# A change to a kernel

A Trainium2 kernel in raw Bass. Each change is traced through the code before it is run; then its result is given, and at the end why.

## The inputs

From the reference program:

~~~python
D_MODEL = 1024
BATCH = 1
SEQ = 1024
DEPTH = 1
SSM_WIDTH = D_MODEL // 2
SSM_GROUP = 16
SSM_GROUPS = SSM_WIDTH // SSM_GROUP
SSM_STATE = 64
N_HEADS = 8
HEAD_DIM = 64
ATTN_WIDTH = N_HEADS * HEAD_DIM
KV_DIM = HEAD_DIM
IDX_HEADS = 4
IDX_DIM = 64
INDEX_TOPK = 256
Q_BLOCK = 128
N_BRANCH = 2
D_FF = -(-8 * D_MODEL // (3 * 256)) * 256
RMS_EPS = 1e-6
DT_MIN = 1e-3
DT_MAX = 1e-1
IN_SIZES = (SSM_WIDTH, ATTN_WIDTH, KV_DIM, KV_DIM, IDX_HEADS * IDX_DIM, IDX_DIM, IDX_HEADS, N_BRANCH * D_MODEL)
IN_COLS = sum(IN_SIZES)
IN_SPLITS = tuple(int(s) for s in np.cumsum(IN_SIZES)[:-1])
DEPTH_2 = 2
SSD_HEAD_DIM = 64
SSD_WIDTH = D_MODEL
SSD_HEADS = SSD_WIDTH // SSD_HEAD_DIM
SSD_GROUPS = 4
SSD_STATE = 128
SSD_CONV = 4
SSD_CHUNK = 128
SSD_CONV_CH = SSD_WIDTH + 2 * SSD_GROUPS * SSD_STATE
DA_QK_DIM = 64
DA_V_DIM = 128
DA_HEADS = D_MODEL // DA_V_DIM
DA_QK_WIDTH = DA_HEADS * 2 * DA_QK_DIM
DA_WIDTH = DA_HEADS * DA_V_DIM
REL_BUCKETS = 32
REL_MAX_DIST = 128
def setup_inputs(seed=0):
    out = dict(first_inputs(seed))
    for name, value in second_inputs(seed + 1).items():
        if name != "x":
            out[name + "_2"] = value
    return out
def setup_inputs(seed=0):
    import zlib
    import numpy as np
    out = dict(_drawn_inputs(seed))
    spreads = {}
    factors = {'norm1_g': 3.127,
     'A_re': 8.0,
     'B_re': 3.105,
     'B_im': 3.172,
     'C_re': 3.15,
     'C_im': 3.205,
     'b_glu': 8.0,
     'q_norm_g': 8.0,
     'k_norm_g': 8.0,
     'idx_k_norm_g': 6.019}
    for name, (base, spread) in spreads.items():
        noise = np.random.default_rng([zlib.crc32(name.encode()), seed]).standard_normal(out[name].shape)
        drawn = base * np.exp(spread * noise) if base else spread * noise
        out[name] = __import__('jax').numpy.asarray(drawn.astype(out[name].dtype))
    for name, factor in factors.items():
        out[name] = (out[name] * factor).astype(out[name].dtype)
    return out
~~~

## The kernel

This version passes the check below. Parts that the changes do not touch are left out, as marked.

~~~python
from contextlib import ExitStack
import numpy as np
import concourse.bass as bass
from concourse import mybir
from concourse.alu_op_type import AluOpType as ALU
F32 = mybir.dt.float32
F32R = mybir.dt.float32r
U32 = mybir.dt.uint32
ACT = mybir.ActivationFunctionType
AX = mybir.AxisListType
P = 128
L = 1024
D = 1024
TT = L // P
KD = D // P
NC = 512
EPS = 1e-6
DMA = 16
HUGE = 1e30
class Place:
# ... lines 21 to 43 left out
        for first, end in runs:
            eng.sem_clear(range(first, end))
        self.cleared, Place.left = self.cleared + Place.left, []
    def sb(self, name, shape, dt=F32, side="left"):
        return self.ctx.enter_context(self.nc.sbuf_tensor(f"{self.tag}_{name}", shape, dt, side=side))
    def ps(self, name, shape, dt=F32):
        return self.ctx.enter_context(self.nc.psum_tensor(f"{self.tag}_{name}", shape, dt))
# ... lines 51 to 56 left out
class Link:
# ... lines 58 to 70 left out
    def end(self, turns):
# ... lines 72 to 111 left out
        at = 0
# ... lines 113 to 173 left out
        self.sa, self.sw = begun.sa + self.more_sa, begun.sw + self.more_sw
# ... lines 175 to 212 left out
def input_norm(nc, tag, x, g, XT, ident, pre, ss):
    with Place(nc, tag) as pl:
# ... lines 215 to 233 left out
        with nc.Block(no_gpsimd_drain=True) as block:
# ... lines 235 to 244 left out
            def _(act):
# ... lines 246 to 248 left out
                def upper(p, k):
                    act.wait_ge(turned, p * KD + k + 1)
                    act.activation(XT[:, 0, k, p * NC:(p + 1) * NC], pT[:, k, :], ACT.Copy,
                                   scale=gc[:, k:k + 1]).then_inc(hi, 1)
# ... lines 253 to 312 left out
S_J = S_GROUPS // 2
# ... lines 314 to 316 left out
S_E, S_CP = 2 * S_J * S_C, 2 * S_J * (S_T + 1) * S_CH
# ... lines 318 to 332 left out
        self.at = {n: self.small[:, i, :] for i, n in enumerate(names)}
# ... lines 334 to 356 left out
def first_projection(nc, tag, XT, segments, pre, ss, kept):
# ... lines 358 to 364 left out
    at, PW, cB, CP, Wn, E = ss.at, ss.PW, ss.cB, ss.CP, ss.Wn, ss.E
# ... lines 366 to 368 left out
    with Place(nc, tag) as pl:
# ... lines 370 to 378 left out
        moved = pl.sem("group_moved")
# ... lines 380 to 559 left out
def reduce_tokens(nc, tag, AT, W, res, out, g, begun, turns=None, XT=None, pre=None, after=()):
# ... lines 561 to 563 left out
    NS = 3
    final = XT is None
    F0 = begun.n
    with Place(nc, tag) as pl:
        a, w = begun.a, begun.w
        sa, sw = begun.sa + begun.spare_sa, begun.sw + begun.spare_sw
        sa = sa + [pl.sb(f"sa{i}", [P, 2, NC], F32R) for i in range(len(sa), NS)]
        sw = sw + [pl.sb(f"sw{i}", [P, 2, D], F32R) for i in range(len(sw), NS)]
# ... lines 572 to 608 left out
        with nc.Block(no_gpsimd_drain=True) as block:
# ... lines 610 to 661 left out
            def _(act):
# ... lines 663 to 670 left out
                def upper(p, k):
                    act.wait_ge(turned, p * KD + k + 1)
                    act.activation(XT[:, 0, k, p * NC:(p + 1) * NC], pT[:, k, :], ACT.Copy,
                                   scale=gc[:, k:k + 1]).then_inc(hi, 1)
# ... lines 675 to 704 left out
            def _(dve):
# ... lines 706 to 722 left out
                def scale(t):
# ... lines 724 to 799 left out
def reduce_tokens_seven(nc, tag, AT, W, res, out, g, begun, turns, X7, W_next):
# ... lines 801 to 803 left out
    NS = 3
    F0 = begun.n
    with Place(nc, tag) as pl:
        a, w = begun.a, begun.w
        sa, sw = X7.sa, X7.sw
# ... lines 809 to 852 left out
        with nc.Block(no_gpsimd_drain=True) as block:
# ... lines 854 to 902 left out
            def _(act):
# ... lines 904 to 911 left out
                def move_early(k):
                    act.wait_ge(turned, k + 1)
                    act.activation(feature(0, k), tokens(pT[:, k, :]), ACT.Copy, scale=gc[:, k:k + 1])
                    act.activation(X7.moving(("B11", "B21")[k // KH], 0, k % KH), pT[:, k, :], ACT.Copy,
                                   scale=gc[:, k:k + 1]).then_inc(early, 1)
# ... lines 917 to 1042 left out
    at = {key: i for i, key in enumerate(order)}
# ... lines 1044 to 1258 left out
def merge_branches(nc, tag, ysT, yaT, Ws, Wa, gT, mT, begun):
    KS = 4
    G = 2 * KD
    with Place(nc, tag) as pl:
# ... lines 1263 to 1273 left out
        first = pl.sem("first_branch_summed")
# ... lines 1275 to 1352 left out
A_H, A_D = 8, 64
I_H = 4
# ... lines 1355 to 1360 left out
def sparse_prepare(nc, tag, p1, gains, F, V, wi, ident, ss, kept):
# ... lines 1362 to 1364 left out
    with Place(nc, tag) as pl:
# ... lines 1366 to 1386 left out
        moved = pl.sem("scan_group_moved")
        out_st = [pl.sem(f"scan_stored{b}") for b in range(B)]
        with nc.Block(no_gpsimd_drain=True) as block:
# ... lines 1390 to 1420 left out
            def _(pool):
# ... lines 1422 to 1426 left out
                for t in range(TT):
# ... lines 1428 to 1431 left out
                    for q0, n, c in ((0, A_H, 0), (A_H, 1, K0 - Q0), (A_H + 1, 1, KI0 - Q0)):
                        v = row[:, s, c:c + n * A_D].rearrange("p (h d) -> p h d", d=A_D)
                        last = pool.tensor_tensor(sq[:, s, q0:q0 + n, :], v, v, ALU.mult)
                    last.then_inc(squared, 1)
            @block.scalar
            def _(act):
# ... lines 1438 to 1446 left out
                for t in range(TT):
# ... lines 1448 to 1454 left out
                    act.activation(wi[:, t:t + 1, :], row[:, s, WI0 - Q0:R].unsqueeze(1), ACT.Copy,
                                   scale=I_H ** -0.5 * A_D ** -0.5).then_inc(copied, 1)
# ... lines 1457 to 1464 left out
            def _(dve):
                link = Link(dve, chain)
                for t in range(TT):
# ... lines 1468 to 1477 left out
                    for q0, n, c, o in ((0, A_H, 0, 0), (A_H, 1, K0 - Q0, 4), (A_H, 1, K0 - Q0, 4.5),
                                        (A_H + 1, 1, KI0 - Q0, 7), (A_H + 1, 1, KI0 - Q0, 7.5)):
                        dst = xs[:, s, :, :].rearrange("p a b -> p (a b)")[:, int(o * P):int(o * P) + n * A_D]
                        last = dve.tensor_tensor(dst.rearrange("p (h d) -> p h d", d=A_D),
# ... lines 1482 to 1490 left out
            def _(pe):
# ... lines 1492 to 1505 left out
                for t in range(TT):
# ... lines 1507 to 1509 left out
                    for k in range(8):
                        last = pe.transpose(pT[:, t % 2, k, :], xs[:, t % 2, k, :], ident[:, :])
# ... lines 1512 to 1523 left out
def masks_and_gates(nc, tag, F, wi, M, XT, Wg, gT, constants):
# ... lines 1525 to 1528 left out
    NB = len(blocks)
    ON_ACT = (NB - 2, NB - 1)
# ... lines 1531 to 1538 left out
    with Place(nc, tag) as pl:
# ... lines 1540 to 1571 left out
        moved = pl.sem("group_moved")
# ... lines 1573 to 1581 left out
        with nc.Block(no_gpsimd_drain=True) as block:
# ... lines 1583 to 1623 left out
            def _(act):
# ... lines 1625 to 1645 left out
                def mask(j):
                    b, _, upto = tail(j)
                    act.wait_ge(chosen, j + 1)
                    act.activation(M[:, mask_at(blocks[b]):mask_at(blocks[b]) + width[b]], upto, ACT.Copy,
                                   scale=HUGE, bias=-HUGE).then_inc(masked, 1)
# ... lines 1651 to 1663 left out
            def _(dve):
# ... lines 1665 to 1704 left out
                last = slice(ON_ACT[0], NB)
# ... lines 1706 to 1761 left out
def attend_and_scan(nc, tag, F, V, M, ident, yT, p1, prm, kept, ysT):
# ... lines 1763 to 1775 left out
    with Place(nc, tag) as pl:
        X = pl.sb("X", [P, 2, 2, L], F32R)
        K = pl.sb("K", [P, 2, L], F32R)
        S = pl.sb("S", [P, 3, L])
        E = pl.sb("E", [P, 2, L])
# ... lines 1781 to 1786 left out
        pE = pl.ps("pE", [P, TT, P])
        pO = pl.ps("pO", [P, 2, P])
# ... lines 1789 to 1803 left out
        CP = s_wide[:, :].rearrange("p (j a n) -> p a j n", a=2, n=P)
# ... lines 1805 to 1814 left out
        moved = pl.sem("exp_moved")
# ... lines 1816 to 1839 left out
        gate = pl.sem("mix_gates_ready")
        gated = pl.sem("mix_gated")
        s_st = pl.sem("scan_output_stored")
        with nc.Block(no_gpsimd_drain=True) as block:
            @block.sync
            def _(sp):
                sp.dma_start(uc, p1[:, 0:S_W].rearrange("(c s) f -> c s f", s=S_T)).then_inc(uc_ld, DMA)
                sp.dma_start(WT, kept["WT"].rearrange("p (a j n) -> p a j n", a=2, n=P)).then_inc(wt_ld, DMA)
                sp.dma_start(s_wide[:, :], kept["E"]).then_inc(e_ld, DMA)
                sp.dma_start(m8, kept["m8"]).then_inc(m8_ld, DMA)
# ... lines 1850 to 1852 left out
                for s in range(S_T):
                    sp.dma_start(MTa[s * S_CH:(s + 1) * S_CH, :, s * S_CH:P],
                                 kept["K"][:, 0:S_GROUPS // 2, 0:P - s * S_CH]).then_inc(mta_ld, DMA)
                sp.wait_ge(zeroed, 2)
                for s in range(S_T):
                    for a in range(2):
                        g = S_GROUPS // 2 + a * S_GROUPS // 4
                        sp.dma_start(MTb[s * S_CH:(s + 1) * S_CH, a, :, s * S_CH:P],
                                     kept["K"][:, g:g + S_GROUPS // 4, 0:P - s * S_CH]).then_inc(mtb_ld, DMA)
# ... lines 1862 to 1904 left out
            def _(pe):
# ... lines 1906 to 1919 left out
                def turn(n):
                    qb, a = n % N // 2, n % 2
                    pe.wait_ge(expd, n + 1)
                    if n:
                        pe.wait_ge(moved, n)
# ... lines 1925 to 1927 left out
                def values(q):
                    qb = q % TT
                    pe.wait_ge(moved, 2 * q + 2)
                    if q:
                        pe.wait_ge(o_out, q)
                    for c in range(qb + 1):
                        mm = pe.matmul(pO[:, :, :].rearrange("p a n -> p (a n)"), V[:, c, :],
                                       ET[:, q % 2, c, :, :].rearrange("p a n -> p (a n)"), start=c == 0, stop=c == qb)
                    mm.then_inc(summed, 1)
# ... lines 1937 to 2018 left out
            def _(dve):
# ... lines 2020 to 2036 left out
                def scan_states():
# ... lines 2038 to 2040 left out
                    for part in range(2):
# ... lines 2042 to 2087 left out
                        dve.sem_inc(scanned, 1)
# ... lines 2089 to 2100 left out
                def gate_output(i):
                    n, h = i // 2, i % 2
                    dve.wait_ge(gate, i + 1)
# ... lines 2104 to 2139 left out
            def _(act):
                def upper_queries(h, cols=slice(0, L)):
# ... lines 2142 to 2144 left out
                    for rows in (slice(0, A_D), slice(A_D, P)):
                        last = act.activation(X[rows, h % 2, 1, cols], F[A_D:P, h, cols], ACT.Copy)
                    last.then_inc(x_hi, 1)
                def exps(n):
# ... lines 2149 to 2153 left out
                    act.activation(E[:, a, 0:wide], S[:, n % 3, 0:wide], ACT.Exp, scale=-1.0, bias=least[:, n % 4, :]).then_inc(expd, 1)
                def move(n):
# ... lines 2156 to 2159 left out
                    act.activation(ET[:, q % 2, 0:qb + 1, a, :], pE[:, 0:qb + 1, :], ACT.Copy).then_inc(moved, 1)
                def keep(q):
# ... lines 2162 to 2167 left out
                    for a in range(2):
                        act.activation(part[a * A_D:(a + 1) * A_D, q % 2, :], pO[A_D:P, a, :], ACT.Copy)
                        last = act.activation(yo[a * A_D:(a + 1) * A_D, qb * P:(qb + 1) * P], pO[0:A_D, a, :], ACT.Copy)
                    last.then_inc(o_out, 1)
# ... lines 2172 to 2195 left out
                for n in range(ITEMS):
# ... lines 2197 to 2211 left out
                    if n == SIGMOID_AT:
                        for i in range(8):
                            act.wait_ge(mix_moved, i + 1)
                            act.activation(mix[:, i, :], mix[:, i, :], ACT.Sigmoid).then_inc(gate, 1)
# ... lines 2216 to 2222 left out
D_H, D_QK, D_V = 8, 64, 128
# ... lines 2224 to 2232 left out
def even_inputs(nc, tag, XT, pre, rest, Wx, Wqk, qkT, Wdt, cw, cb, ident, bcT, xbt, rel_bias, one_hot, skew, far, lam, lam_src, mixer):
# ... lines 2234 to 2244 left out
    at = {key: i for i, key in enumerate(order)}
    R = 5
    FEATURES = X2 // P
    with Place(nc, tag) as pl:
# ... lines 2249 to 2280 left out
        bank = pl.ps("bank", [P, 8, NC])
# ... lines 2282 to 2290 left out
        moved = pl.sem("group_moved")
# ... lines 2292 to 2299 left out
        kept = pl.sem("tokens_moved")
# ... lines 2301 to 2354 left out
        with nc.Block(no_gpsimd_drain=True) as block:
# ... lines 2356 to 2380 left out
            def _(pe):
# ... lines 2382 to 2387 left out
                def turn_steps():
                    pe.wait_ge(dt_mv, 1)
                    pe.wait_ge(row_mv, D_H)
# ... lines 2391 to 2399 left out
                def turn(q):
                    pe.wait_ge(gated, q + 1)
                    if q:
                        pe.wait_ge(kept, q)
# ... lines 2404 to 2406 left out
                for i in range(NA):
# ... lines 2408 to 2410 left out
                    if i >= B:
                        pe.wait_ge(moved, i - B + 1)
# ... lines 2413 to 2424 left out
                for i, (name, c) in enumerate(order):
                    bx, by, bz = banks(c)
                    pe.wait_ge(op_lo, i + 1)
                    if name == "P1" and c == 1:
                        pe.wait_ge(moved, NA)
# ... lines 2430 to 2435 left out
                    if name == "P5":
                        if c == 0:
                            pe.wait_ge(moved, NA)
# ... lines 2439 to 2460 left out
            def _(act):
# ... lines 2462 to 2486 left out
                def gate(q):
                    act.wait_ge(conved, q + 1)
                    act.activation(y[:, q % 2, :], y[:, q % 2, :], ACT.Silu).then_inc(gated, 1)
                def keep(q):
# ... lines 2491 to 2493 left out
                    act.activation(t[:, q % 2, :, :], pT, ACT.Copy).then_inc(kept, 1)
# ... lines 2495 to 2504 left out
                for i in range(NA):
# ... lines 2506 to 2508 left out
                    act.activation(stage[:, i % B, :], bank[:, i % B, :], chunks[i // G][2]).then_inc(moved, 1)
# ... lines 2510 to 2581 left out
            def _(dve):
# ... lines 2583 to 2591 left out
                def put_together():
                    dve.wait_ge(row_mv, D_H)
                    for b in range(B):
                        dve.wait_ge(bias_st[b], D_H // B * DMA)
# ... lines 2596 to 2601 left out
                    dve.sem_inc(whole, 1)
# ... lines 2603 to 2645 left out
                dve.tensor_copy(wide[:, :, :], tab[:, :].unsqueeze(2).to_broadcast([BUCKETS + 1, D_H, P])).then_inc(wided, 1)
# ... lines 2647 to 2714 left out
            def _(pool):
# ... lines 2716 to 2735 left out
                def store_tokens(q):
                    m = tile_of(q)
                    pool.wait_ge(kept, q + 1)
# ... lines 2739 to 2746 left out
                def bias_row(h):
                    pool.wait_ge(row_mv, h + 1)
                    pool.dma_start(skew.rearrange("(p h m) -> p h m", h=D_H, m=SKEW)[:, h, :],
                                   bias_stage[:, h % B, 0:SKEW]).then_inc(bias_st[h % B], DMA)
                for i in range(NA):
                    W, dst, func, col = chunks[i // G]
                    g = i % G
                    pool.wait_ge(moved, i + 1)
                    pool.dma_start(dst[g * P:(g + 1) * P, col:col + NC], stage[:, i % B, :]).then_inc(out_st[i % B], DMA)
                    if 1 <= i <= D_H // 2:
# ... lines 2757 to 2777 left out
                for b in range(B):
                    pool.wait_ge(out_st[b], NA // B * DMA)
                    pool.wait_ge(part_st[b], (NP - CONVED) * 2 * DMA)
                    pool.wait_ge(bias_st[b], D_H // B * DMA)
# ... lines 2782 to 2784 left out
class MixerStart:
# ... lines 2786 to 2819 left out
    def logarithms(self, act):
# ... lines 2821 to 2823 left out
        act.activation(self.work[1], self.work[1], ACT.Exp, scale=-1.0).then_inc(self.exps, 1)
# ... lines 2825 to 2855 left out
class AttentionStart:
    def __init__(self, nc, tag, qkT, vg, skew):
        self.qkT, self.vg, self.skew = qkT, vg, skew
        self.place = pl = Place(nc, tag).__enter__()
        self.near = pl.sb("near", [P, D_H, NEAR], side="right")
        self.X = pl.sb("X", [P, 2, 6, L], F32R, side="right")
        self.VG = [pl.sb("VG0", [P, 2, TT, D_V], side="right")]
# ... lines 2863 to 2866 left out
    def load_near(self, sp):
        n = D_H * SKEW - 1
        ahead = self.skew[P - 1:P - 1 + P * n].rearrange("(p n) -> p n", n=n)
        for h in range(D_H):
# ... lines 2871 to 2889 left out
def ssd_mixer(nc, tag, mixer, attention, xbt, bcT, z, norm_w, ident, yT):
# ... lines 2891 to 2893 left out
    with Place(nc, tag) as pl:
        NS = 3
        X = pl.sb("X", [P, NS, XB2])
# ... lines 2897 to 2906 left out
        YT = pl.sb("YT", [P, 2, KD, P])
# ... lines 2908 to 2948 left out
        with nc.Block(no_gpsimd_drain=True) as block:
            @block.sync
            def _(sp):
# ... lines 2952 to 2967 left out
                def store(c):
                    sp.wait_ge(ev, 2 * c + 2)
                    sp.dma_start(yT[:, c * P:(c + 1) * P].rearrange("(k p) l -> p k l", p=P), YT[:, c % 2, :, :]).then_inc(out_st[c % 2], DMA)
# ... lines 2971 to 2996 left out
            def _(pool):
# ... lines 2998 to 3005 left out
                pool.tensor_copy(unit[:, :], ident[:, :]).then_inc(rounded, 1)
# ... lines 3007 to 3025 left out
            def _(pe):
# ... lines 3027 to 3068 left out
                def turn(c, h):
# ... lines 3070 to 3072 left out
                    for k in range(4):
                        mm = pe.transpose(pT[:, k, :], Y[:, c % 2, (4 * h + k) * P:(4 * h + k + 1) * P], ident[:, :])
# ... lines 3075 to 3097 left out
            def _(act):
# ... lines 3099 to 3114 left out
                def move(c, h):
# ... lines 3116 to 3118 left out
                    act.activation(YT[:, c % 2, 4 * h:4 * h + 4, :], pT[:, :, :], ACT.Copy).then_inc(ev, 1)
# ... lines 3120 to 3139 left out
            def _(dve):
# ... lines 3141 to 3152 left out
                def gate(c):
                    dve.wait_ge(y1, c + 1)
                    dve.wait_ge(z_ld[c % NS], (c // NS + 1) * DMA)
                    dve.tensor_tensor(Y[:, c % 2, :], Y[:, c % 2, :], Z[:, c % NS, :], ALU.mult).then_inc(y2, 1)
# ... lines 3157 to 3167 left out
                for c in range(NCH):
# ... lines 3169 to 3172 left out
                    if c:
                        gate(c - 1)
# ... lines 3175 to 3191 left out
                gate(NCH - 1)
                mean(NCH - 1)
                norm(NCH - 1)
def bucket_one_hot():
    rel = 2 * P - 1 - np.arange(SKEW)
    n = np.maximum(rel, 0)
    exact = BUCKETS // 2
    large = exact + (np.log(np.maximum(n, 1).astype(np.float32) / exact) / np.log(MAX_DIST / exact)
                     * (BUCKETS - exact)).astype(np.int32)
# ... lines 3201 to 3207 stand in the diff
        near, X, VG = start.near, start.X, start.VG
        VG.append(pl.sb("VG1", [P, 2, TT, D_V]))
        near_ld, x_ld, v_ld, g_ld = start.near_ld, start.x_ld, start.v_ld, start.g_ld
        B = pl.sb("B", [P, 2, L])
        S = pl.sb("S", [P, 2, 2, L])
        E = pl.sb("E", [P, 2, 2, L])
# ... lines 3214 to 3216 left out
        O = pl.sb("O", [P, 2, TT, D_V])
        junk = pl.sb("junk", [P, 2, D_V])
        hs = pl.sb("hs", [P, 2, 4, TT])
        YT = pl.sb("YT", [P, TT, P])
        sw = pl.sb("sw", [P, 1])
# ... lines 3222 to 3227 stand in the diff
        logits_done = pl.sem("head_logits_ready")
        passed = pl.sem("passed")
        passed_pool = pl.sem("passed_pool")
        dots = pl.sem("logits_ready")
# ... lines 3232 to 3236 left out
        moved = pl.sem("moved")
        summed = pl.sem("values_summed")
        kept = pl.sem("output_kept")
        sqd = pl.sem("output_squared")
# ... lines 3241 to 3243 left out
        hn = pl.sem("head_normed")
        gat = pl.sem("head_gated")
        h_tr = pl.sem("head_transposed")
        h_mv = pl.sem("head_moved")
# ... lines 3248 to 3251 left out
        def heads(eng, body):
            for h in range(D_H):
                body(h, h % 2, h // 2, h == 0, h == D_H - 1)
        with nc.Block(no_gpsimd_drain=True) as block:
            @block.sync
            def _(sp):
                sp.dma_start(sw[:, :], subln.rearrange("(p o) -> p o", o=1), allow_slow_non_contiguous=True).then_inc(w_ld, DMA)
                start.load_values(sp, 1)
                start.load_gates(sp, 1)
                for h in range(2, D_H):
                    sp.wait_ge(summed, (h - 1) * TT + 2)
                    start.load_values(sp, h)
                    sp.wait_ge(gat, h + 1)
                    start.load_gates(sp, h)
                begun.load(sp)
            @block.gpsimd
            def _(pool):
# ... lines 3269 to 3275 stand in the diff
                        pool.sem_inc(yt_free, 1)
                pool.memset(flip[:, :], 0.0).then_inc(zeroed, 1)
                pool.wait_ge(zeroed, 1)
                pool.affine_select(out=flip[:, :], in_=flip[:, :], compare_op=ALU.not_equal, fill=1.0,
                                   base=1 - P, pattern=[[1, P]], channel_multiplier=1).then_inc(flipped, 1)
                pool.wait_ge(flipped, 1)
                for h in range(D_H):
                    if h + 2 < D_H:
                        pool.wait_ge(logits_done, h + 1)
                        start.load_parts(pool, h + 2)
                    store(h)
            @block.tensor
# ... lines 3288 to 3294 stand in the diff
                    for a in range(2):
                        n = h * N + 2 * qb + a
                        pe.wait_ge(masked, n + 1)
                        for c in range(0, (qb + 1) * P, NC):
                            k = min(NC, (qb + 1) * P - c)
                            for part in range(2):
                                mm = pe.matmul(pS[:, a, c // NC, 0:k], X[:, s, a, qb * P:(qb + 1) * P],
                                               X[:, s, 2 + 2 * part + a, c:c + k], start=part == 0, stop=part == 1)
                        mm.then_inc(dots, 1)
                    if qb == TT - 1:
                        pe.wait_ge(dots, (h + 1) * N)
                        pe.sem_inc(logits_done, 1)
                def values(h, s, r, qb):
                    m = h * TT + qb
                    if qb == 0:
                        pe.wait_ge(v_ld[s], (r + 1) * DMA)
                    pe.wait_ge(moved, m + 2)
                    pe.wait_ge(kept, m + 1)
                    for c in range(qb + 1):
                        mm = pe.matmul(pO[:, qb % 2, 0:D_V], ET[:, qb % 2, c, :], VG[s][:, 0, c, :],
                                       start=c == 0, stop=c == qb)
                    mm.then_inc(summed, 1)
                def turn(h, qb):
# ... lines 3318 to 3335 stand in the diff
                        logits(h, s, 0)
                        logits(h, s, 1)
                    for k in range(TT):
                        if k + 2 < TT:
                            logits(h, s, k + 2)
                        elif not last:
                            logits(h + 1, 1 - s, k + 2 - TT)
                        if k > 0:
                            values(h, s, r, k - 1)
                        elif not first:
                            values(h - 1, 1 - s, r if s else r - 1, TT - 1)
                        if k in TURN_STEPS and not first:
                            turn_head(h - 1, 1 - s, TURN_STEPS.index(k))
# ... lines 3349 to 3356 stand in the diff
                dve.sem_inc(comb, 2)
                dve.sem_inc(gat, 2)
# ... lines 3359 to 3365 stand in the diff
                    w, m = (qb + 1) * P, h * TT + qb
                    v = mx[:, qb % 4, :, :]
                    if qb == 0:
                        dve.wait_ge(b_in, 2 * (h + 1))
                    for a in range(2):
                        dve.wait_ge(dots, 2 * m + a + 1)
                        dve.wait_ge(expd, 2 * m + a + 1)
                        dve.sem_inc(passed, 1)
# ... lines 3374 to 3387 left out
                def mean(h, s):
                    dve.wait_ge(sqd, (h + 1) * TT + 2)
                    dve.tensor_scalar(hs[:, s, 1, :], hs[:, s, 0, :], 1.0 / D_V, EPS, ALU.mult, ALU.add).then_inc(hm, 1)
                def norm(h, s):
# ... lines 3392 to 3398 stand in the diff
                    if first:
                        bias(h, s, 0)
                    for k in range(TT):
                        if k + 1 < TT:
# ... lines 3403 to 3421 stand in the diff
                act.sem_inc(moved, 1)
                act.sem_inc(sqd, 2)
                act.sem_inc(kept, 2)
                act.sem_inc(h_mv, 1)
                act.wait_ge(sw_in, 1)
                def keep(h, s, qb):
# ... lines 3428 to 3434 stand in the diff
                        act.wait_ge(masked, 2 + (h - 1) * N)
                    act.activation(B[:, s, 0:L - NEAR].unsqueeze(1),
                                   far[:, h:h + 1].unsqueeze(2).to_broadcast([P, 1, L - NEAR]), ACT.Copy).then_inc(b_in, 1)
                    act.activation(B[:, s, L - NEAR:L].unsqueeze(1), near[:, h:h + 1, :], ACT.Copy).then_inc(b_in, 1)
                def exps(h, qb):
                    m, w = h * TT + qb, (qb + 1) * P
                    act.wait_ge(comb, m + 1)
                    for a in range(2):
                        act.wait_ge(masked, 2 * m + a + 3)
                        act.activation(E[:, qb % 2, a, 0:w], S[:, qb % 2, a, 0:w], ACT.Exp, scale=-1.0, bias=mx[:, qb % 4, a, 0:1],
                                       accum_out=mx[:, qb % 4, a, 2:3]).then_inc(expd, 1)
                def move(h, qb):
# ... lines 3447 to 3449 left out
                    act.activation(ET[:, qb % 2, 0:qb + 1, :], pE[:, 0:qb + 1, :], ACT.Copy).then_inc(moved, 1)
                def squares(h, s, qb):
                    m = h * TT + qb
                    act.wait_ge(kept, m + 3)
                    act.wait_ge(sqd, m + 1)
                    act.activation(junk[:, qb % 2, :], O[:, s, qb, :], ACT.Square, accum_out=hs[:, s, 0, qb:qb + 1]).then_inc(sqd, 1)
                def root(h, s):
# ... lines 3457 to 3467 stand in the diff
                        set_bias(h, s)
                        exps(h, 0)
                    for k in range(TT):
                        if k + 1 < TT:
                            exps(h, k + 1)
                        elif not last:
                            exps(h + 1, 0)
                        if k in TURN_STEPS and not first:
                            move_head(h - 1, TURN_STEPS.index(k))
                        move(h, k)
                        if k > 0:
                            keep(h, s, k - 1)
                            squares(h, s, k - 1)
                        elif not first:
                            keep(h - 1, 1 - s, TT - 1)
# ... lines 3483 to 3489 stand in the diff
                heads(act, body)
# ... lines 3491 to 3498 stand in the diff
LEVELS = 7
HALVES = [P >> (i + 1) for i in range(LEVELS)]
SUBS = LEVELS + 2
# ... lines 3502 to 3512 left out
def odd_recurrence(nc, tag, XT, W, lower, masks, norm_w, ident, yT, pre, begun, KE):
    C = TT
# ... lines 3515 to 3535 left out
    for n in range(-1, R_H + 2):
        A, B, Cs, Pn = kind(n)
        for half in range(2):
            if Cs:
                turns["O", n - 2, half] = len(turns)
# ... lines 3541 to 3543 left out
    with Place(nc, tag) as pl:
# ... lines 3545 to 3551 left out
        F = pl.sb("F", [P, 3, L])
# ... lines 3553 to 3561 left out
        O = pl.sb("O", [P, 2, C, R_D])
        junk = pl.sb("junk", [P, 2, R_D])
        hs = pl.sb("hs", [P, 2, 4, C])
        YT = pl.sb("YT", [P, C, P])
# ... lines 3566 to 3568 left out
        pO = pl.ps("pO", [P, 2, NC])
        pS = pO[:, :, 2 * R_D:3 * R_D]
# ... lines 3571 to 3579 left out
        moved = pl.sem("group_moved")
# ... lines 3581 to 3589 left out
        at = pl.sem("weights_taken")
# ... lines 3591 to 3598 left out
        sqd = pl.sem("output_squared")
# ... lines 3600 to 3602 left out
        hn = pl.sem("head_normed")
# ... lines 3604 to 3622 left out
        with nc.Block(no_gpsimd_drain=True) as block:
            @block.sync
            def _(sp):
# ... lines 3626 to 3639 left out
                def step(n, j):
# ... lines 3641 to 3644 left out
                    if Cs and j == 6:
                        sp.wait_ge(tm, turns["O", n - 2, 1] + 1)
                        sp.dma_start(yT[(n - 2) * P:(n - 1) * P, :], YT[:, :, :].rearrange("p c t -> p (c t)")
                                     ).then_inc(out_st, DMA)
                        if n < R_H + 1:
                            sp.wait_ge(out_st, (n - 1) * DMA)
                            sp.sem_inc(yt_free, 1)
# ... lines 3652 to 3657 left out
            def _(pe):
                def group(g):
# ... lines 3660 to 3663 left out
                    if g >= 2:
                        pe.wait_ge(moved, g - 1)
# ... lines 3666 to 3675 left out
                def turn(key, of):
# ... lines 3677 to 3679 left out
                    for c in range(4):
                        mm = pe.transpose(pK[:, c, :], of(4 * key[2] + c), ident[:, :])
                    mm.then_inc(tr, 1)
                def step(n, j):
# ... lines 3684 to 3708 left out
                    if B:
                        i = m * C + j
                        if j == 0:
                            pe.wait_ge(moved, 4 * ig_chunk(m) + 4)
# ... lines 3713 to 3715 left out
                        if i >= 2:
                            pe.wait_ge(sqd, i - 1)
# ... lines 3718 to 3720 left out
                        mm = pe.matmul(pO[:, j % 2, 0:R_D], AT[:, sb, j, :], V[:, sb, j, :], start=True, stop=j == 0)
                        if j:
                            pe.wait_ge(su, m * (C - 1) + j)
                            mm = pe.matmul(pO[:, j % 2, 0:R_D], F[:, m % 3, j * P:(j + 1) * P], ST[:, :], start=False, stop=True)
                        mm.then_inc(ch, 1)
                    if Cs and j in (3, 4):
                        pe.wait_ge(hg, n - 1)
                        turn(("O", n - 2, j - 3), lambda c: O[:, s, c, :])
# ... lines 3729 to 3733 left out
            def _(dve):
# ... lines 3735 to 3765 left out
                def step(n, j):
                    A, B, Cs, Pn = kind(n)
                    m, s, sb = n - 1, n % 2, 1 - n % 2
                    if Cs and j == 0:
                        dve.wait_ge(sqd, (n - 1) * C)
# ... lines 3771 to 3774 left out
                        dve.tensor_tensor(O[:, s, :, :], O[:, s, :, :], hs[:, s, 3, :].unsqueeze(2).to_broadcast([P, C, R_D]),
                                          ALU.mult).then_inc(hn, 1)
# ... lines 3777 to 3793 left out
                    if A and j < LEVELS:
                        h = HALVES[j]
                        dve.wait_ge(es, n * LEVELS + j + 1)
                        for e in range(2):
                            for w, x, u in ((1, Q, 1 - e), (0, KK, e)):
                                d = factors(n, j, w)[:, :, :, u, :]
                                last = dve.tensor_tensor(d, sides(x[:, s, :], h)[:, :, e, :, u, :], d, ALU.mult)
                        last.then_inc(qk, 1)
# ... lines 3802 to 3805 left out
                    if B:
# ... lines 3807 to 3814 left out
                        if j == 0 and m >= 2:
                            dve.wait_ge(tr, turns["O", m - 2, 1] + 1)
                        dve.tensor_copy(O[:, sb, j, :], pO[:, j % 2, 0:R_D]).then_inc(om, 1)
# ... lines 3818 to 3823 left out
            def _(act):
# ... lines 3825 to 3827 left out
                def evict(g):
# ... lines 3829 to 3831 left out
                    if what == 0:
# ... lines 3833 to 3839 left out
                        act.activation(dst, acc[:, g % 2, :], ACT.Copy).then_inc(moved, 1)
                    else:
# ... lines 3842 to 3846 left out
                        act.activation(G[:, h % 2, 2 * q:2 * q + 2, :], a[:, :, R_D:CW], ACT.Copy).then_inc(moved, 1)
                def move(key, dst):
                    k = turns[key]
                    act.wait_ge(tr, k + 1)
                    if key[0] == "O":
                        act.activation(dst[:, 0::2, :], pK[:, 0::2, :], ACT.Copy, scale=nw[:, :])
                        act.activation(dst[:, 1::2, ::-1], pK[:, 1::2, :], ACT.Copy, scale=nw[:, :]).then_inc(tm, 1)
                    else:
                        act.activation(dst, pK[:, :, :], ACT.Copy).then_inc(tm, 1)
                def step(n, j):
# ... lines 3857 to 3879 left out
                    if Pn and j == 4:
                        h = n + 1
                        act.wait_ge(moved, 4 * qf_chunk(h) + 4)
# ... lines 3883 to 3886 left out
                    if not Pn and j == 4 and n >= 1 and n - 1 < R_H:
                        act.wait_ge(moved, 4 * ig_chunk(n - 1) + 4)
# ... lines 3889 to 3895 left out
                    if Cs and j in (3, 4):
# ... lines 3897 to 3899 left out
                        move(("O", n - 2, half), YT[:, 4 * half:4 * half + 4, :])
# ... lines 3901 to 3903 left out
                    if B:
                        i = m * C + j
                        act.wait_ge(om, i + 1)
                        if i >= 2:
                            act.wait_ge(sqd, i - 1)
                        act.activation(junk[:, j % 2, :], pO[:, j % 2, 0:R_D], ACT.Square,
                                       accum_out=hs[:, sb, 0, j:j + 1]).then_inc(sqd, 1)
                items(step, begin)
            @block.gpsimd
            def _(pool):
# ... lines 3914 to 3926 left out
                def exponents(n, j):
# ... lines 3928 to 3931 left out
                    for e in range(2):
# ... lines 3933 to 3935 left out
                        last = pool.tensor_tensor(factors(n, j, 0)[:, :, :, e, :], mid, b[:, :, :, e, :], ALU.subtract)
                    last.then_inc(ds, 1)
                def step(n, j):
# ... lines 3939 to 3942 left out
                    if A and j == 0:
                        if n:
                            pool.wait_ge(tr, turns["K", n - 1, 1] + 1)
                        for e in range(2):
                            b, edge = parity(BB[:, s, :], e), (P - 1) * (1 - e)
                            last = pool.tensor_tensor(parity(KE[:, :], e), b[:, :, edge:edge + 1].to_broadcast([P, C // 2, P]), b,
                                                      ALU.subtract)
                        last.then_inc(bl, 1)
                    if Cs and j == 1:
                        pool.wait_ge(hn, n - 1)
                        pool.wait_ge(sg, n)
                        pool.tensor_tensor(O[:, s, :, :], O[:, s, :, :], G[:, s, :, :], ALU.mult).then_inc(hg, 1)
# ... lines 3955 to 3969 left out
def build_program(nc, a, out):
# ... lines 3971 to 3973 left out
    kept = {"E": scratch("scan_decays", P, S_E), "m8": scratch("scan_radius", P, S_J), "CP": scratch("scan_out", P, S_CP),
# ... lines 3975 to 3981 left out
    vg, skew = scratch("v_g", L, 2 * D), scratch("skew", P * D_H * SKEW)
# ... lines 3983 to 3985 left out
    with ExitStack() as ctx:
        ident = ctx.enter_context(nc.sbuf_tensor("ident", [P, P], F32))
        make_identity(nc, ident)
        s5 = {n: a[n][0] for n in ("D_skip", "w_glu", "b_glu")}
        w = a["w_in"][0]
        with ExitStack() as first:
            XT = first.enter_context(nc.sbuf_tensor("l0_XT", [P, 2, KD, L], F32R, side="right"))
            late = Place(nc, "l0s").__enter__()
            with Place(nc, "l0w") as pw:
                pre = FirstChunk(pw, NC, [w[:, 0:NC]])
                ss = StateSpace(pw, late, a["s_parameters"])
                input_norm(nc, "l0_norm", a["x"][0], a["norm1_g"][0], XT, ident, pre, ss)
                first_projection(nc, "in", XT, ((w[:, 0:2 * NC], p1[:, 0:2 * NC], False, ACT.Copy),
                                                (w[:, 2 * NC:WI0 + I_H], p1[:, 2 * NC:WI0 + I_H], False, ACT.Copy)), pre,
                                 ss, kept)
            with Place(nc, "att") as pa:
                F = pa.sb("F", [P, 8, L])
# ... lines 4003 to 4005 left out
                sparse_prepare(nc, "ap", p1, (a["q_norm_g"][0], a["k_norm_g"][0], a["idx_k_norm_g"][0]), F, V, wi, ident, ss, kept)
# ... lines 4007 to 4009 left out
                first.close()
                attend_and_scan(nc, "aa", F, V, M, ident, yaT, p1, s5, kept, ysT)
# ... lines 4012 to 4014 left out
        with Place(nc, "ffn") as pl:
            chunks = a["w_ffn_gate"].shape[2] // P
            X7 = SevenProducts(pl, begun, following, [a[n][0][:, 0:P] for n in ("w_ffn_gate", "w_ffn_up")], chunks)
            reduce_tokens_seven(nc, "out1", mT, a["w_out"][0], a["x"][0], x1, a["norm2_g"][0], begun, (ident, ident), X7,
                                [a[n][0][:, P:2 * P] for n in ("w_ffn_gate", "w_ffn_up")])
            out1_first, begun = begun, following
            begun.spare_sa, begun.spare_sw = out1_first.sa, out1_first.sw
# ... lines 4022 to 4024 left out
        far = dif.sb("far", [P, D_H])
        lam = dif.sb("lam", [P, 1])
        flip = dif.sb("flip", [P, P])
        with Place(nc, "l1") as pl:
            XT = pl.sb("XT", [P, 2, KD, L], F32R)
            pre = FirstChunk(pl, NC, [e[:, Z_AT:Z_AT + NC]])
            reduce_tokens(nc, "down", hT, a["w_ffn_down"][0], x1, x2, a["norm_w_2"][0], begun, (ident, ident), XT, pre, stored)
# ... lines 4032 to 4034 left out
            even_inputs(nc, "even", XT, pre, (
# ... lines 4036 to 4039 left out
                a["conv_w_2"][0], a["conv_b_2"][0], ident, bcT, xbt, a["rel_bias_2"], a["one_hot"], skew,
# ... lines 4041 to 4043 left out
        ssd_mixer(nc, "ssd", mixer, attention, xbt, bcT, z, a["ssd_norm_w_2"][0], ident, yT[0:X2, :])
        stored = diff_attend(nc, "da", attention, far, lam, a["subln_w_2"][0], ident, flip, yT[X2:X2 + D, :], begun)
        attention.close()
        o = a["odd_w_in_2"][0]
        with Place(nc, "l2") as pl:
            XT = pl.sb("XT", [P, 2, KD, L], F32R)
            pre = FirstChunk(pl, 2 * P, [o[:, 0:P], o[:, R_W:R_W + P]])
            reduce_tokens(nc, "out2", yT, a["even_w_out_2"][0], x2, x3, a["norm_w_2"][1], begun, (ident, flip), XT, pre, stored)
            begun.close()
            mixer.close()
            KE = pl.sb("KE", [P, L])
# ... lines 4055 to 4085 left out
~~~

## The check

Each version is built for the chip and then run in the instruction-level simulator with its race detector on. The run must end, and the outputs must be finite and agree with the reference within bounds. A version can fail by a data race, a semaphore race, a deadlock, NaN or inf, wrong values, a read of memory that it has not written, or a refusal by the build. The simulator fills memory that was never written with NaN and refuses most reads of bytes that still belong to an earlier tile. The race detector takes semaphore waits and drains, with what follows from them, as order. Queue order serves between TensorE's matmuls and transposes, except in the row-tile case below; on another engine it does not order a compute instruction's write after an earlier compute instruction's read, whatever the distance. It also counts as data races, when nothing orders them, two engines on one PSUM bank and 32-partition quadrant, reads included; two matmuls from different row tiles of one tiling mode into one bank and quadrant; and two Pool instructions in which different Q7 cores both read or both write the same 16 partitions, the cores being counted from each operand's start partition. A wait on an engine's compute instruction covers its earlier compute instructions. Most reads of SBUF or PSUM bytes last written under another tensor's name are refused, padding included.

## Change 1, to the kernel above

~~~diff
--- before.py
+++ after.py
@@ -3201,7 +3201,8 @@
     bucket = np.where(n < exact, n, np.minimum(large, BUCKETS - 1))
     bucket = np.where(rel < 0, BUCKETS, bucket)
     return (bucket[None, :] == np.arange(BUCKETS + 1)[:, None]).astype(np.float32)
-GATE_STEP, TURN_STEPS = 3, (3, 4)
+BIAS_STEP, GATE_STEP, NORM_STEP, TURN_STEPS = 0, 1, 3, (4, 5, 7)
+TURN_TILES = ((0, 3), (3, 6), (6, 8))
 def diff_attend(nc, tag, start, far, lam, subln, ident, flip, yT, begun):
     N = 2 * TT
     with Place(nc, tag) as pl:
@@ -3222,6 +3223,8 @@
         pS = pl.ps("pS", [P, 2, 2, NC])
         pE = pl.ps("pE", [P, TT, P])
         pO = pl.ps("pO", [P, 2, NC])
+        pH = pO[:, :, D_V:NC].rearrange("p b (k n) -> p b k n", n=P)
+        PIECES = len(TURN_TILES)
         w_ld = pl.sem("weight_loaded")
         sw_in = pl.sem("weight_scaled")
         b_in = pl.sem("bias_ready")
@@ -3269,7 +3272,7 @@
                 pl.clear_left(pool)
                 pool.sem_inc(yt_free, 1)
                 def store(h):
-                    pool.wait_ge(h_mv, 2 * h + 3)
+                    pool.wait_ge(h_mv, (h + 1) * PIECES + 1)
                     pool.dma_start(yT[bass.ds(h * P, P), :], YT[:, :, :].rearrange("p a b -> p (a b)")).then_inc(out_st, DMA)
                     if h + 1 < D_H:
                         pool.wait_ge(out_st, (h + 1) * DMA)
@@ -3288,7 +3291,7 @@
             def _(pe):
                 pe.sem_inc(turned, 2)
                 pe.sem_inc(summed, 2)
-                pe.sem_inc(h_tr, 4)
+                pe.sem_inc(h_tr, 2 * PIECES)
                 def logits(h, s, qb):
                     if qb == 0:
                         pe.wait_ge(x_ld[s], (h // 2 + 1) * 6 * DMA)
@@ -3318,18 +3321,15 @@
                     m = h * TT + qb
                     pe.wait_ge(comb, m + 3)
                     pe.wait_ge(moved, m + 1)
-                    if qb == TT // 2:
-                        pe.wait_ge(h_mv, 2 * h + 1)
                     for c in range(qb + 1):
                         mm = pe.transpose(pE[:, c, :], W[:, qb % 2, c * P:(c + 1) * P], ident[:, :])
                     mm.then_inc(turned, 1)
                 def turn_head(h, s, i):
-                    pe.wait_ge(gat, h + 3)
-                    pe.wait_ge(h_mv, 2 * h + i + 1)
-                    if i == 0:
-                        pe.wait_ge(moved, (h + 1) * TT + 1)
-                    for c in range(TT // 2):
-                        mm = pe.transpose(pE[:, TT // 2 + c, :], O[:, s, i * (TT // 2) + c, :], ident[:, :])
+                    pe.wait_ge(hn, h + 1)
+                    pe.wait_ge(h_mv, h * PIECES + max(i, 1))
+                    at, end = TURN_TILES[i]
+                    for c in range(at, end):
+                        mm = pe.transpose(pH[:, i % 2, c - at, :], O[:, s, c, :], ident[:, :])
                     mm.then_inc(h_tr, 1)
                 def body(h, s, r, first, last):
                     if first:
@@ -3349,8 +3349,8 @@
                         turn(h, k)
                 heads(pe, body)
                 values(D_H - 1, 1, (D_H - 1) // 2, TT - 1)
-                turn_head(D_H - 1, 1, 0)
-                turn_head(D_H - 1, 1, 1)
+                for i in range(PIECES):
+                    turn_head(D_H - 1, 1, i)
             @block.vector
             def _(dve):
                 dve.sem_inc(masked, 2)
@@ -3359,7 +3359,7 @@
                 dve.wait_ge(w_ld, DMA)
                 dve.tensor_scalar(sw[:, :], sw[:, :], 1.0 - LAM_INIT, None, ALU.mult).then_inc(sw_in, 1)
                 def gate(h, s):
-                    dve.wait_ge(hn, h + 1)
+                    dve.wait_ge(sqd, (h + 1) * TT + 2)
                     dve.wait_ge(g_ld[s], (h // 2 + 1) * DMA)
                     dve.tensor_tensor(O[:, s, :, :], O[:, s, :, :], VG[s][:, 1, :, :], ALU.mult).then_inc(gat, 1)
                 def bias(h, s, qb):
@@ -3392,7 +3392,7 @@
                     dve.wait_ge(hr, h + 1)
                     dve.reciprocal(hs[:, s, 3, :], hs[:, s, 2, :]).then_inc(hi, 1)
                     dve.wait_ge(hi, h + 1)
-                    dve.wait_ge(kept, (h + 1) * TT + 2)
+                    dve.wait_ge(gat, h + 3)
                     dve.tensor_tensor(O[:, s, :, :], O[:, s, :, :], hs[:, s, 3, :].unsqueeze(2).to_broadcast([P, TT, D_V]),
                                       ALU.mult).then_inc(hn, 1)
                 def body(h, s, r, first, last):
@@ -3403,19 +3403,18 @@
                             bias(h, s, k + 1)
                         elif not last:
                             bias(h + 1, 1 - s, 0)
-                        if k == GATE_STEP and not first:
-                            gate(h - 1, 1 - s)
                         combine(h, k)
                         if k == 5 and last:
                             begun.subtract(dve)
-                        if k == 1 and not first:
+                        if k == GATE_STEP and not first:
                             mean(h - 1, 1 - s)
-                        if k == 2 and not first:
+                            gate(h - 1, 1 - s)
+                        if k == NORM_STEP and not first:
                             norm(h - 1, 1 - s)
                 heads(dve, body)
                 mean(D_H - 1, 1)
+                gate(D_H - 1, 1)
                 norm(D_H - 1, 1)
-                gate(D_H - 1, 1)
             @block.scalar
             def _(act):
                 act.sem_inc(expd, 4)
@@ -3428,7 +3427,7 @@
                     act.wait_ge(summed, h * TT + qb + 3)
                     act.wait_ge(inv, 2 * (h * TT + qb) + 2)
                     if qb == 0:
-                        act.wait_ge(h_tr, 2 * h + 2)
+                        act.wait_ge(h_tr, (h + 1) * PIECES)
                     act.activation(O[:, s, qb, :], pO[:, qb % 2, 0:D_V], ACT.Copy, scale=mx[:, qb % 4, 0, 3:4]).then_inc(kept, 1)
                 def set_bias(h, s):
                     if h >= 2:
@@ -3457,11 +3456,11 @@
                     act.wait_ge(hm, h + 1)
                     act.activation(hs[:, s, 2, :], hs[:, s, 1, :], ACT.Sqrt).then_inc(hr, 1)
                 def move_head(h, i):
-                    act.wait_ge(h_tr, 2 * h + i + 5)
+                    act.wait_ge(h_tr, (h + 2) * PIECES + i + 1)
                     if i == 0:
                         act.wait_ge(yt_free, h + 1)
-                    at = i * (TT // 2)
-                    act.activation(YT[:, at:at + TT // 2, :], pE[:, TT // 2:TT, :], ACT.Copy, scale=sw[:, :]).then_inc(h_mv, 1)
+                    at, end = TURN_TILES[i]
+                    act.activation(YT[:, at:end, :], pH[:, i % 2, 0:end - at, :], ACT.Copy, scale=sw[:, :]).then_inc(h_mv, 1)
                 def body(h, s, r, first, last):
                     if first:
                         act.wait_ge(near_ld, D_H * DMA)
@@ -3483,7 +3482,7 @@
                             squares(h - 1, 1 - s, TT - 1)
                         if k == 1 and not first:
                             root(h - 1, 1 - s)
-                        if k == 3 and not last:
+                        if k == BIAS_STEP and not last:
                             set_bias(h + 1, 1 - s)
                         if k == 4 and last:
                             begun.round(act)
@@ -3491,8 +3490,8 @@
                 keep(D_H - 1, 1, TT - 1)
                 squares(D_H - 1, 1, TT - 1)
                 root(D_H - 1, 1)
-                move_head(D_H - 1, 0)
-                move_head(D_H - 1, 1)
+                for i in range(PIECES):
+                    move_head(D_H - 1, i)
     return [(out_st, D_H * DMA)]
 R_H, R_D = 16, 128
 R_W = R_H * R_D
~~~

### Trace

1. The hunks, in order.
- Constants: `GATE_STEP` 3→1, `NORM_STEP` 3, `BIAS_STEP` 0, `TURN_STEPS` (4, 5, 7), `TURN_TILES` of 3, 3 and 2 tiles.
- `pH`: a view of columns 128..511 of both `pO` banks, shape [128, 2, 3, 128]; `PIECES` = 3.
- Pool `store`: `h_mv` threshold becomes 3h+4.
- `h_tr` is seeded with 6 instead of 4.
- `turn` loses its `h_mv` wait at qb = 4.
- `turn_head` waits on `hn` instead of `gat`, on `h_mv` ≥ 3h+max(i,1), loses the `moved` wait, and writes `pH[:, i % 2]` instead of `pE[:, 4:8]`.
- PE tail: three `turn_head` calls.
- DVE `gate` waits on `sqd`; `norm` waits on `gat`; the order becomes mean, gate, norm, in body and tail.
- ACT `keep` threshold on `h_tr` becomes 3(h+1); `move_head` waits 3(h+2)+i+1 and reads `pH`; `set_bias` moves to k = 0; the tail has three moves.

2. Shape and space. `pO` is [128, 2, 512] fp32, so each index is one 2 KiB bank. 384 columns split into 3 × 128, enough for the largest piece. No new PSUM tensor is allocated. The fp32 transpose into PSUM and the ScalarE read of PSUM are legal operands. `pH` shares the name of `pO`, and each piece is written by `turn_head` before `move_head` reads `0:end - at`.

3. Counts. `h_mv` = 1 + completed moves; move (h, i) brings it to 3h+i+2. Store h waits for 3h+4, the value after i = 2: h = 0 gives 4, h = 7 gives 25. `h_tr` = 6 + completed turns; turn (h, i) brings it to 3h+i+7, which equals the `move_head` wait (h+2)·3+i+1. `keep` at qb = 0 waits 3h+3, the value after turn (h−2, 2); for h = 0, 1 the seed of 6 meets 3 and 6. All agree.

4. Reuse of the `pH` columns. Turn (h, 2) writes bank 0 and waits `h_mv` ≥ 3h+2, which is move (h, 0), the earlier reader of bank 0. Turn (h, 0) and (h, 1) wait 3h+1, move (h−1, 2), which covers the earlier ACT moves. By address the columns are guarded.

5. Bank sharing. The Trainium skill, PSUM — Partial Sum Buffer, states that two engines on one bank and quadrant collide even at disjoint columns, so the guard has to be by bank. Users of bank b: PE `values` (qb % 2 = b), PE `turn_head` (i % 2 = b), ACT `keep` (qb % 2 = b), ACT `move_head`. All span 128 partitions. `kept` = 2 + completed keeps; keep m brings it to m+3. `summed` likewise: values m brings it to m+3.

PE order for head h ≥ 1: k=4: logits 6, values(h,3) bank 1, turn_head(h−1,0) bank 0, turn 4. k=5: logits 7, values(h,4) bank 0, turn_head(h−1,1) bank 1, turn 5. k=6: values(h,5) bank 1. k=7: values(h,6) bank 0, turn_head(h−1,2) bank 0, turn 7.

ACT order: k=3: exps 4, move 3, keep(h,2) bank 0. k=4: exps 5, move_head 0 bank 0, move 4, keep(h,3) bank 1. k=5: move_head 1 bank 1, move 5, keep(h,4) bank 0. k=7: move_head 2 bank 0, move 7, keep(h,6) bank 0.

6. Is turn_head(0,0), writing bank 0 at k=4 of head 1, ordered after keep(1,2), which reads `pO[:, 0, 0:128]`? keep(1,2) is m = 10 and brings `kept` to 13. What PE has waited for before the transpose:
- values(1,3), m = 11: `pe.wait_ge(moved, m + 2)` = 13, which is move(1,3); `pe.wait_ge(kept, m + 1)` = 12, which is keep(1,1). ACT issues move(1,3) before keep(1,2), so neither covers it.
- turn(1,3), m = 11: `comb` ≥ 14, combine(1,3) if the seed of 2 is followed by one increment per combine; `moved` ≥ 12, move(1,2).
- `hn` ≥ 1: norm(0) at DVE k=3, after `hr` (root at ACT k=1) and `gat`.
- `h_mv` ≥ 1: the seed.
- logits(1,6), n = 16+12+a: `masked` ≥ 29, 30. With the seed of 2 this is the bias pass of (1,5), which DVE runs at k=4. Its printed wait is `expd` ≥ 2m+a+1 with m = 13, so 27, 28; with the seed of 4 that is the 23rd and 24th exp, exps(1,3), issued at ACT k=2. Combine(1,3) precedes it on DVE; exps(1,3) is the natural source there too.
Lines 3374 to 3387, the rest of `bias` and `combine`, are left out. No printed wait carries keep(1,2) to PE. In the other direction keep(1,2) waits `summed` ≥ 13, values(1,2), issued before the transpose. The ACT read and the PE write of bank 0 stand unordered on the printed lines: a bank conflict.

7. The second piece. turn_head(0,1) writes bank 1 at k=5; keep(1,3) reads bank 1 at ACT k=4 and brings `kept` to 14. values(1,4) waits `kept` ≥ 13 and `moved` ≥ 14, move(1,4), issued before keep(1,3). `h_mv` ≥ 1 adds nothing. logits(1,7) reaches back through bias(1,6) to exps(1,4), at ACT k=3. On PE, keep(1,3) waits only for values(1,3). The same conflict appears on bank 1, and repeats for heads 2 to 7.

8. The remaining bank pairs. values(1,4) on bank 0 against move_head 0: `moved` ≥ 14 is move(1,4), issued after move_head 0 on ACT, which covers it. values(1,5) against move_head 1 closes the same way through move(1,5). At k=7 values(1,6) waits `kept` ≥ 15, keep(1,4); keep(1,6) follows move_head 2, which waited on `h_tr`, so it is after the transpose. The tail has a further case: turn_head(7, i) waits `hn` ≥ 8, reached through gate's `sqd` wait after squares(7,7) and keep(7,7), so the tail is ordered.

9. Removed waits in `turn` and `turn_head`. Both guarded the use of `pE[:, 4:8]` by head transposes. `pE` now serves only `turn` and `move`, and `pe.wait_ge(moved, m + 1)` remains.

10. Gate before norm. `gate` overwrites `O[:, s]` after `sqd` ≥ 8(h+1)+2, all squares of the head, each of which waited on its keep. The mean square is therefore still taken from ungated values, and both factors are elementwise, so the product is unchanged up to rounding. `norm` waits `gat` ≥ h+3, gate(h) with seed 2; `turn_head` waits `hn` ≥ h+1. `sp.wait_ge(gat, h + 1)` still means gate(h−2).

11. `set_bias` at k=0. set_bias(h+1) waits `masked` ≥ 2+16h, all passes of head h−1, the last readers of that slot of `B`; these ran at DVE k=6 of head h−1. `b_in` counts are unchanged. No cycle arises.

12. Deadlock. turn_head 0 at PE k=4 needs norm at DVE k=3, which needs root at ACT k=1 and mean at DVE k=1, which needs squares at ACT k=0. move_head 2 at ACT k=7 follows exps(h+1,0), whose logits PE issued at k=6. Store h then frees `yt_free` for the next head's k=4. Every wait points backward.

13. Weighing. Build, counts, values and progress hold. The fault met first should be step 6: PE transposes into bank 0 of `pO` while nothing printed orders ACT's keep(1,2) read of that bank, with step 7 following on bank 1. A `first_mm` clear does no numeric harm, since no accumulation group is open across the transposes. The forecast is a data race by PSUM bank conflict; the residual doubt is an unseen wait in `combine` or `bias`.

Verdict before the run: it fails with a data race (chance of passing: 7 in 100).

### Result

The version failed with a data race.

~~~text
PsumBankConflict: PSUM bank conflict (core 0): PE WRITE(da_pO) and the earlier Activation READ(da_pO) both use PSUM bank 6, partitions 0-31, and nothing orders them: the earlier instruction is Activation instruction #1583 and engine PE is only synchronized with Activation instructions through #1582.
Prior Instruction I-23653 : ACT Activation wait:S[da_weights_ready]>=22 out=[dt.float32@da_O_set+1280:[[2048, 128], [1, 128]]] in=[dt.float32@da_pO_set:[[1024, 128], [1, 128]], 0, dt.float32@da_mx_set+19:[[32, 128], [1, 1]], 0] func=ActivationFunctionType.Copy  update:S[da_output_kept]++1
Current Instruction I-21187 :  PE Matmult wait:S[da_head_moved]>=1 out=[dt.float32@da_pO_set+128:[[1024, 128], [1, 128]]] in=[dt.float32@ident_set:[[128, 128], [1, 128]], dt.float32@da_O_set:[[2048, 128], [1, 128]]] start_tensor_calc=True stop_tensor_calc=True is_transpose=True tile_size=(128, 128) tile_position=(0, 0) 
~~~

## Trying a fix

Step 6 found it: #1583, waiting `da_weights_ready` >= 22 and writing `da_O_set+1280`, is keep(1,2); the `da_pO_set+128` write is turn_head(0,0). PE must wait `kept` >= 13. Step 7's bank 1 gap needs 14. The body wait recurs per head, sparing the tail an unreachable count.

~~~diff
--- before.py
+++ after.py
@@ -3346,4 +3346,5 @@
                             values(h - 1, 1 - s, r if s else r - 1, TT - 1)
                         if k in TURN_STEPS and not first:
+                            pe.wait_ge(kept, h * TT + k + 1)
                             turn_head(h - 1, 1 - s, TURN_STEPS.index(k))
                         turn(h, k)
~~~

At k = 4, 5 and 7 the wait covers keep(h,2), keep(h,3) and keep(h,5), each issued by ACT one step earlier and fed by values that PE has already issued, so no cycle should form. At k = 7 bank 0 was already covered by the wait in `values`. The tail still relies on `hn`. The remaining risk is a second conflict or a semaphore race around left-out lines; the printed bank pairs all close. Chance of passing: 90 in 100.

The patched version passed the check.

The run confirms that ordering `turn_head` after the keeps cures the conflict; the patched version was not run on a chip. At k = 4 and 5 the waits are exact. At k = 7 `kept` ≥ 8h + 8 asks for keep(h,5), on bank 1, though `values(h, 6)` had already waited for keep(h,4) on bank 0, so that wait adds order. Step 7's bank 1 gap was never run alone. The change is kept whole.

## Why change 1 failed

The rule comes from the Trainium skill, PSUM — Partial Sum Buffer: two engines on one bank and quadrant collide even at disjoint columns, with an error status and wrong reads. A chip would be harmed whenever the two overlap. Before the change only `values` wrote the banks of `pO`, after `pe.wait_ge(kept, m + 1)`, the keep two items back on the same bank; the head transposes went to `pE`.

The trace in hindsight. Steps 5 and 6 decided it and hold. Step 6 rested on the left-out lines of `bias` and `combine` and assumed their increments; the message settles that no unseen wait carries keep(1,2) to PE. Step 7's bank 1 conflict was not reached by the failing run; the patched version orders it as well. Step 13's remark on `first_mm` was not tested alone, though the patched version passed with the transposes still in those banks.

To carry over. When a change moves a PE output into spare columns of a PSUM bank already in use, list every ScalarE or VectorE access to that bank in the quadrants that the new write covers, and find for each what orders it before or after that write; guards by address do not suffice.
